# A change to a kernel

A Trainium2 kernel in raw Bass. Each change is traced through the code before it is run; then its result is given, and at the end why.

## The inputs

From the reference program:

~~~python
D_MODEL = 1024
BATCH = 1
SEQ = 256
DEPTH = 1
DEC_BATCH = 8
DEC_SEQ = 4
PAST_LEN = 2048
PAGE_SIZE = 128
POOL_WINDOWS = (2, 4, 8, 16)
POOL_GROUPS = 4
POOL_GROUP_DIM = D_MODEL // 8
D_POOL = POOL_GROUPS * POOL_GROUP_DIM
POOL_BUF = 16 - 1
RET_HEADS = 4
RET_DK = D_MODEL // 8
RET_DV = D_MODEL // 4
D_RET_K = RET_HEADS * RET_DK
D_RET_V = RET_HEADS * RET_DV
RET_CHUNK = 128
ROPE_BASE = 10000.0
IN_WIDTHS = (D_POOL, D_RET_K, D_RET_K, D_RET_V, D_RET_V, D_MODEL, D_MODEL)
D_IN = D_POOL + 2 * D_RET_K + 2 * D_RET_V + 2 * D_MODEL
N_EXPERTS = 64
TOP_K = 8
N_GROUPS = 8
TOPK_GROUPS = 4
D_EXPERT = D_MODEL // 4
ROUTED_SCALE = 2.5
N_MOD = 6
EPS = 1e-6
kernel_name = "hybrid_pool_retention_moe_decode_step"
_drawn_inputs = setup_inputs
def setup_inputs(seed: int = 0) -> dict:
    key = jax.random.key(seed)
    ks = jax.random.split(key, 32)
    nrm = jax.random.normal
    f32 = jnp.float32
    inp = {
        "x_prompt": nrm(ks[0], (BATCH, SEQ, D_MODEL), f32),
        "x_sample": nrm(ks[1], (DEC_BATCH, DEC_SEQ, D_MODEL), f32),
        "c_prompt": nrm(ks[2], (BATCH, D_MODEL), f32),
        "c_sample": nrm(ks[3], (DEC_BATCH, D_MODEL), f32),
        "state_pool": nrm(ks[4], (DEPTH, DEC_BATCH, POOL_BUF, D_POOL), f32),
        "state_ret": 0.5 * nrm(ks[5], (DEPTH, DEC_BATCH, RET_HEADS, RET_DK, RET_DV), f32),
        "w_ada": 0.5 * D_MODEL ** -0.5 * nrm(ks[6], (DEPTH, D_MODEL, N_MOD * D_MODEL), f32),
        "b_ada": 0.01 * nrm(ks[7], (DEPTH, N_MOD * D_MODEL), f32),
        "g_norm1": 1.0 + 0.01 * nrm(ks[8], (DEPTH, D_MODEL), f32),
        "w_in": D_MODEL ** -0.5 * nrm(ks[9], (DEPTH, D_MODEL, D_IN), f32),
        "w_pool_group": POOL_GROUP_DIM ** -0.5 * nrm(ks[10], (DEPTH, POOL_GROUPS, POOL_GROUP_DIM, POOL_GROUP_DIM), f32),
        "pool_scale": 1.0 + 0.1 * nrm(ks[11], (DEPTH, D_POOL), f32),
        "w_branch_pool": D_POOL ** -0.5 * nrm(ks[12], (DEPTH, D_POOL, D_MODEL), f32),
        "w_branch_ret": D_RET_V ** -0.5 * nrm(ks[13], (DEPTH, D_RET_V, D_MODEL), f32),
        "w_out": D_MODEL ** -0.5 * nrm(ks[14], (DEPTH, D_MODEL, D_MODEL), f32),
        "g_norm2": 1.0 + 0.01 * nrm(ks[15], (DEPTH, D_MODEL), f32),
        "w_router": D_MODEL ** -0.5 * nrm(ks[16], (DEPTH, D_MODEL, N_EXPERTS), f32),
        "b_router": 0.01 * nrm(ks[17], (DEPTH, N_EXPERTS), f32),
        "w_exp_gate": D_MODEL ** -0.5 * nrm(ks[18], (DEPTH, N_EXPERTS, D_MODEL, D_EXPERT), f32),
        "w_exp_up": D_MODEL ** -0.5 * nrm(ks[19], (DEPTH, N_EXPERTS, D_MODEL, D_EXPERT), f32),
        "w_exp_down": D_EXPERT ** -0.5 * nrm(ks[20], (DEPTH, N_EXPERTS, D_EXPERT, D_MODEL), f32),
        "w_sh_gate": D_MODEL ** -0.5 * nrm(ks[21], (DEPTH, D_MODEL, D_EXPERT), f32),
        "w_sh_up": D_MODEL ** -0.5 * nrm(ks[22], (DEPTH, D_MODEL, D_EXPERT), f32),
        "w_sh_down": D_EXPERT ** -0.5 * nrm(ks[23], (DEPTH, D_EXPERT, D_MODEL), f32),
        "g_final": 1.0 + 0.01 * nrm(ks[24], (D_MODEL,), f32),
    }
    return inp
def setup_inputs(seed=0):
    import zlib
    import numpy as np
    out = dict(_drawn_inputs(seed))
    spreads = {}
    factors = {}
    for name, (base, spread) in spreads.items():
        noise = np.random.default_rng([zlib.crc32(name.encode()), seed]).standard_normal(out[name].shape)
        drawn = base * np.exp(spread * noise) if base else spread * noise
        out[name] = __import__('jax').numpy.asarray(drawn.astype(out[name].dtype))
    for name, factor in factors.items():
        out[name] = (out[name] * factor).astype(out[name].dtype)
    return out
~~~

## The kernel

This version passes the check below. Parts that the changes do not touch are left out, as marked.

~~~python
from contextlib import ExitStack
import numpy as np
import concourse.bass as bass
from concourse import mybir
ALU = mybir.AluOpType
ACT = mybir.ActivationFunctionType
F32 = mybir.dt.float32
F32R = mybir.dt.float32r
I32 = mybir.dt.int32
AX_X = mybir.AxisListType.X
P = 128
D = 1024
KD = D // P
SEQ, DEC_B, DEC_L = 256, 8, 4
NS = DEC_B * DEC_L
T = SEQ + NS
TOK = [(0, P), (P, P), (SEQ, NS)]
PAST = 2048
WINDOWS = (2, 4, 8, 16)
PB = 15
G = 4
DV = 256
CHUNK = 128
NMOD = 6
NSEQ = 1 + DEC_B
CQ = 32
AC = 4 * 512
E = 64
NG, EG = 8, 8
DE = 256
SCALE_OUT = 2.5
EPS = 1e-6
BC = 512
RING = 3
LOW = -1e30
C_ID, C_SWAP, C_ONES = 0, P, 2 * P
C_COS = 3 * P
C_SIN = C_COS + T
C_INTRA = C_SIN + T
C_QDEC = C_INTRA + G * P
C_INTRAS = C_QDEC + G * (CHUNK + NS)
C_ICNT = C_INTRAS + G * NS
C_KDEC = C_ICNT + G * 16
C_KDECS = C_KDEC + G
C_ROWB = C_KDECS + G
C_UP = C_ROWB + DEC_B
C_SLOT = C_UP + P
C_ENUM = C_SLOT + P
C_OVER = C_ENUM + 1
C_FULL = C_OVER + 40
C_QUAD = C_FULL + 4
C_TIE = C_QUAD + 9
C_TIECOL = C_TIE + E
C_RANK = C_TIECOL + 1
C_CAP = C_RANK + E
NC_COLS = C_TIE
NC_ALL = C_CAP + E
C = 64
KEY0 = 1000.0
FIXED = 4
N_LH = 7
HEAVY = N_LH + 1
LIGHT = 4 * N_LH
MID = E - FIXED - HEAVY - LIGHT
F_LH = FIXED
F_H = F_LH + 5 * N_LH
F_M = F_H + 1
UNIT = {"light": (4, 32), "mid": (2, 64), "heavy": (1, 128)}
MAX_OVER = 36
NCH = E + 40
MIN_Q, MAX_Q = MID // 4, (MID + MAX_OVER) // 4
Z_U, Z_Q, Z_K, Z_G, Z_A, Z_B = 0, 4, 8, 12, 20, 28
NZ = 36
V_ADA, V_G1, V_G2, V_GF, V_PS = 0, 48, 56, 64, 72
NV = 76
def entry_ranks():
    r = np.zeros(E)
    r[0:FIXED] = np.arange(FIXED)
    heavy, mid, light = FIXED, FIXED + HEAVY, FIXED + HEAVY + MID
    for t in range(N_LH):
        r[F_LH + 5 * t:F_LH + 5 * t + 4] = light + 4 * t + np.arange(4)
        r[F_LH + 5 * t + 4] = heavy + t
    r[F_H] = heavy + N_LH
    r[F_M:E] = mid + np.arange(MID)
    return r
def entry_caps(r):
    cap = np.full(E, 64.0)
    cap[(r >= FIXED) & (r < FIXED + HEAVY)] = 128.0
    cap[r >= E - LIGHT] = 32.0
    return cap
def log_decays():
    f = np.float32
    return np.log(f(1.0) - np.power(f(2.0), f(-5.0) - np.arange(G, dtype=f))).astype(f)
def shape_constants():
# ... lines 95 to 100 left out
    pos = np.concatenate([np.arange(SEQ), np.tile(PAST + np.arange(DEC_L), DEC_B)]).astype(f)
# ... lines 102 to 132 left out
def bcast(ap, at, n):
    wide = ap.unsqueeze(at)
    shape = list(wide.shape)
    shape[at] = n
    return wide.broadcast_to(shape)
def build(nc, consts, x_prompt, x_sample, c_prompt, c_sample, state_pool, state_ret, w_ada, b_ada, g_norm1,
# ... lines 139 to 144 left out
    with ExitStack() as ctx:
        def sb(name, shape):
            return ctx.enter_context(nc.sbuf_tensor(name, shape, F32))
        def sb_r(name, shape):
            return ctx.enter_context(nc.sbuf_tensor(name, shape, F32R))
        def sem(name):
            return ctx.enter_context(nc.semaphore(name))
        xT = sb("xT", [P, KD, T])
        hT = sb("hT", [P, KD, T])
        cst = sb("cst", [P, NC_COLS])
# ... lines 155 to 163 left out
        def mb(name, shape):
            return mixer.enter_context(nc.sbuf_tensor(name, shape, F32))
        ring = mb("ring", [P, RING, KD * BC])
        split = ExitStack()
        t_hi, t_lo = ([split.enter_context(nc.sbuf_tensor(f"t_{name}{j}", [P, KD, P], F32R)) for j in range(4)]
                      for name in ("hi", "lo"))
        x_hi = split.enter_context(nc.sbuf_tensor("x_hi", [P, KD, T], F32R))
        x_lo = split.enter_context(nc.sbuf_tensor("x_lo", [P, KD, T], F32R))
        split.close()
        S = mb("S", [P, G, DEC_B, DV])
        scratch = mb("scratch", [P, 5100])
        v = mb("v", [P, 3, D])
        zT = mb("zT", [P, NZ, T])
# ... lines 177 to 193 left out
        sh_gu = shared.enter_context(nc.sbuf_tensor("sh_gu", [P, 2, KD, DE], F32))
        sh_dn = shared.enter_context(nc.sbuf_tensor("sh_dn", [P, 2, D], F32))
# ... lines 196 to 213 left out
        ids = ctx.enter_context(nc.sbuf_tensor("ids", [1, NCH], I32))
        nquads = ctx.enter_context(nc.sbuf_tensor("nquads", [1, 2], I32))
        routing = ExitStack()
        def rb(name, shape):
            return routing.enter_context(nc.sbuf_tensor(name, shape, F32))
# ... lines 219 to 233 left out
        ident = cst[:, C_ID:C_ID + P]
# ... lines 235 to 239 left out
        vrow = scratch[:, 3072:3072 + P]
        crow = scratch[0:NSEQ, 3200:3200 + D]
        prow = sT[:, :, :].rearrange("p u t -> p (u t)")[0:DEC_B * PB, 0:G * P]
        LP, LS = SEQ + PB, DEC_L + PB
        PW = G * LP + G * DEC_B * LS
# ... lines 245 to 252 left out
        bank = [ctx.enter_context(nc.psum_tensor(f"bank{i}", [P, 512], F32)) for i in range(8)]
# ... lines 254 to 256 left out
            def __init__(self):
                self.n = 0
            def take(self, k=1):
                a = self.n
                self.n += k
                return a if k == 1 else range(a, a + k)
        def bk(ringno, n):
            return ringno * 4 + n % 4
        def fill_wait(pe, r, n, more=0):
            if isinstance(more, int) and n + 4 * more < 4:
                return
            pe.wait_ge(free[bk(r, n)], n // 4 + more)
        def read_wait(eng, r, n, more=0):
            eng.wait_ge(ready[bk(r, n)], n // 4 + 1 + more)
        def drain_wait(eng, r, n, more=0):
            eng.wait_ge(free[bk(r, n)], n // 4 + 1 + more)
        Z, Y = Tiles(), Tiles()
        z_x = Z.take(KD)
        z_vec = Z.take()
        z_n1 = Z.take()
        z_ara = [Z.take()]
        y_moda = [Y.take()]
        z_vt = Z.take(8)
        z_uqk = Z.take(12)
        z_swap = Z.take(8)
        z_v = Z.take(6)
        z_pool = Z.take()
# ... lines 284 to 305 left out
        Z_END, Y_END = Z.n, Y.n
# ... lines 307 to 309 left out
            def __init__(self):
                self.n = 0
                self.count = [0] * 8
            def on(self, b):
                self.count[b] += 1
                return b, self.count[b] - 1
            def take(self, k=1):
                got = [self.on((self.n + j) % 8) for j in range(k)]
                self.n += k
                return got[0] if k == 1 else got
        M = Fills()
# ... lines 321 to 335 left out
        B_GU, B_T, B_C = 0, 1, 2
        B_RING = (3, 4, 5, 6, 7)
# ... lines 338 to 357 left out
            def ring(self, k):
                got = [M.on(B_RING[(Turn.spin + j) % 5]) for j in range(k)]
                Turn.spin += k
                return got
            def entry_of(self, s):
                return self.entry + sum(UNIT[k][0] for k in self.kinds[:s])
            def follow(self, last):
                self.a_before, self.c_before = last.a, [last.c[-1], *self.c]
        def turn_before(f):
            return f[0], f[1] - per[f[0]]
        LH, MM = ("light", "heavy"), ("mid", "mid")
# ... lines 369 to 384 left out
        before = list(M.count)
# ... lines 386 to 395 left out
        def at(q, step, base):
            return base if q is None else q * step + base
        def slots_of(kind, s):
            return {"light": (0, 1, 2, 3), "mid": (2 * s, 2 * s + 1), "heavy": (4,)}[kind]
        def loads_of(turn, kind, q):
            if kind == "heavy":
                return at(q, 1, turn.nth_heavy + 1)
            return at(q, 1, turn.n + 1 - (turn.n > t_heavy.n))
        def later(f, q):
            return f[1] if q is None else q * per[f[0]] + f[1]
        def m_fill_wait(pe, f, q=None):
            if f[1] > 0:
                pe.wait_ge(mfree[f[0]], later(f, q))
        def m_read_wait(eng, f, q=None):
            eng.wait_ge(mready[f[0]], later((f[0], f[1] + 1), q))
        def m_drain_wait(eng, f, q=None):
            eng.wait_ge(mfree[f[0]], later((f[0], f[1] + 1), q))
        ld = {k: sem(f"loaded_{k}") for k in ("consts", "x", "small", "pool", "state", "wpg", "router", "tables")}
        ring_in = [sem(f"ring_in{i}") for i in range(RING)]
        stored = sem("stored")
        S_ = {}
        for name in ("eps", "ada_used", "xT_sq", "h1", "rot", "qd_s", "pm", "kbl", "osq", "sig_ab", "silu_g",
                     "gated", "merged", "x1_sq", "h2", "router_set", "x2_sq", "yT", "gates_s", "yh_s", "sg_s", "xh_s", "y_staged",
                     "tile_hi", "tile_lo", "x_hi", "x_lo",
# ... lines 420 to 422 left out
        N_ADA_A, N_UQK, N_V, N_FM, N_ADA_B = 4, 3, 2, 6, 8
# ... lines 424 to 435 left out
        N_TILES = 4 * (N_V + N_UQK + N_FM)
        TILES_PER_TURN = 4 * RING
        def raw_tile(t):
            return wblk(N_ADA_A + t // 4)[:, :, t % 4 * P:(t % 4 + 1) * P]
        last_fill.update({n_br + j: (0, z_r[4 * j + 3]) for j in range(2)})
        last_fill.update({n_wo + j: (0, z_m[4 * j + 3]) for j in range(2)})
        def slot(n):
            return n % RING
        def wblk(n):
            return ring[:, slot(n), :].rearrange("p (k c) -> p k c", k=KD)
        def arrived(pe, n, more=0):
            pe.wait_ge(ring_in[slot(n)], 16 * (n // RING + 1) + more)
        def slabs(n):
            return ring[:, slot(n), :].rearrange("p (k c) -> p k c", k=2)
        def ada_slabs(g, j):
            return wada.rearrange("(k p) c -> p k c", p=P)[:, 2 * j:2 * j + 2, bass.ds(AC * g, AC)]
        def cols(w, c0):
            return w.rearrange("(k p) c -> p k c", p=P)[:, :, bass.ds(c0, BC)]
# ... lines 454 to 457 left out
        def strided(ap):
            return ap.rearrange("p (q k) -> p k q", k=KD)
        def grouped(ap, c):
            return ap.rearrange("p (k q) -> p k q", k=KD)[:, :, 64 * c:64 * c + 64]
        rat = [0]
        def part(n):
            rat[0] += n
            return rwork[:, rat[0] - n:rat[0]]
        def by_token(n):
            return part(3 * n).rearrange("p (t e) -> p t e", t=3)
# ... lines 468 to 477 left out
        def table(at_, n):
            return ctab[:, at_ - C_TIE:at_ - C_TIE + n]
        N_FRONT_STORES = 1 + 2 + 1 + G
        block = ctx.enter_context(nc.Block())
        def load_turns(eng, less=0):
            eng.wait_ge(S_["chunks_s"], 2)
            return eng.value_load(nquads[0:1, less:less + 1], min_val=MIN_Q - less, max_val=MAX_Q - less)
        @block.sync
        def _(sp):
            sp.dma_start(xin[:, 0:2, :], x_prompt[0].rearrange("(t p) d -> p t d", p=P)).then_inc(ld["x"], 16)
            sp.dma_start(xin[0:NS, 2, :], x_sample.rearrange("b l d -> (b l) d")).then_inc(ld["x"], 16)
            sp.dma_start(cst[:, :], consts[:, 0:NC_COLS]).then_inc(ld["consts"], 16)
            sp.dma_start(crow[0:1, :], c_prompt).then_inc(ld["small"], 16)
            sp.dma_start(crow[1:NSEQ, :], c_sample).then_inc(ld["small"], 16)
            for row, src, n in ((V_ADA, b_ada, 48), (V_G1, g_norm1, 8), (V_G2, g_norm2, 8), (V_PS, pool_scale, 4)):
                sp.dma_start(vrow[row:row + n, :], src[0].rearrange("(r c) -> r c", c=P)).then_inc(ld["small"], 16)
            sp.dma_start(vrow[V_GF:V_GF + 8, :], g_final.rearrange("(r c) -> r c", c=P)).then_inc(ld["small"], 16)
            def used(n):
                if n in last_fill:
                    read_wait(sp, *last_fill[n])
                if n in ada_count:
                    sp.wait_ge(S_["ada_used"], ada_count[n])
                if N_ADA_A <= n <= n_adab:
                    sp.wait_ge(S_["tile_lo"], 4 * (n - N_ADA_A + 1))
            def stream(n, src):
                if n >= RING:
                    used(n - RING)
                sp.dma_start(slabs(n) if n < N_ADA_A or n_adab <= n < n_bp else wblk(n), src)\
                  .then_inc(ring_in[slot(n)], 16)
            def load_gate_up(dst, wg, wu, arrive):
                sp.dma_start(dst[:, 0, :, :], wg).then_inc(arrive, 16)
                sp.dma_start(dst[:, 1, :, :], wu).then_inc(arrive, 16)
            def routed(e):
                return (w_exp_gate[0, bass.ds(e, 1)].rearrange("a (p k) f -> p (a k) f", p=P),
                        w_exp_up[0, bass.ds(e, 1)].rearrange("a (p k) f -> p (a k) f", p=P),
                        w_exp_down[0, bass.ds(e, 1)].rearrange("a (p f) d -> p (a f) d", p=P))
            for j in range(N_ADA_A):
                stream(j, ada_slabs(0, j))
            sp.dma_start(prow, state_pool[0].rearrange("b r c -> (b r) c")).then_inc(ld["pool"], 16)
            for j in range(N_V):
                stream(n_v + j, cols(win, BC * (N_UQK + j)))
            for j in range(N_UQK):
                stream(n_uqk + j, cols(win, BC * j))
            sp.dma_start(wpg[:, :, :], w_pool_group[0].rearrange("g c d -> c g d")).then_inc(ld["wpg"], 16)
            sp.dma_start(wrt[:, :, :], w_router[0].rearrange("(k p) e -> p k e", p=P)).then_inc(ld["router"], 16)
            sp.dma_start(brow[:, :], bcast(b_router[0], 0, P)).then_inc(ld["router"], 16)
            for j in range(N_FM):
                stream(n_fm + j, cols(win, BC * (N_UQK + N_V + j)))
            sp.dma_start(new_pool_sample[0, :, 0:PB - DEC_L, :], state_pool[0, :, DEC_L:PB, :]).then_inc(stored, 16)
            for j in range(N_ADA_B):
                if j == RING:
                    read_wait(sp, 0, z_fm[-1])
                    sp.wait_ge(S_["tile_lo"], N_TILES + 4)
                    for h in range(G):
                        sp.dma_start(S[:, h, :, :], state_ret[0, :, h].rearrange("b d e -> d b e"))\
                          .then_inc(ld["state"], 16)
                stream(n_adab + j, ada_slabs(1 + j // 4, j % 4))
            used(n_bp - RING)
            sp.dma_start(ring[:, slot(n_bp), :].rearrange("p (k c) -> p k c", k=G),
                         w_branch_pool[0].rearrange("(k p) c -> p k c", p=P)).then_inc(ring_in[slot(n_bp)], 16)
            for n in z_tail:
                drain_wait(sp, 0, n)
            sp.dma_start(new_pool_prompt[0, 0], ptail[0:PB, 0, :]).then_inc(stored, 16)
            sp.dma_start(new_pool_sample[0, :, PB - DEC_L:PB, :],
# ... lines 542 to 549 left out
            for j in range(2):
                stream(n_wo + j, cols(w_out[0], BC * j))
            drain_wait(sp, 1, y_s1[G - 1])
            sp.dma_start(new_ret_prompt[0, 0].rearrange("h d e -> d h e"), SP0[:, :, :]).then_inc(stored, 16)
            for h in range(G):
                for n in y_ss[h]:
                    drain_wait(sp, 1, n)
                sp.dma_start(new_ret_sample[0, :, h].rearrange("b d e -> d b e"), S[:, h, :, :]).then_inc(stored, 16)
            sp.wait_ge(stored, 16 * N_FRONT_STORES)
            sp.dma_start(ctab[:, :], consts[0:E, C_TIE:NC_ALL]).then_inc(ld["tables"], 16)
            load_gate_up(w_gu[0], *routed(0)[0:2], gu_in[0])
            for j in range(2):
# ... lines 562 to 568 left out
            def expert(entry):
                return routed(sp.value_load(ids[0:1, bass.ds(entry, 1)], min_val=0, max_val=E - 1))
            def load_down(j, wd):
                sp.dma_start(w_dn[j][:, :, :], wd).then_inc(dn_in[j], 16)
# ... lines 573 to 631 left out
        def _(pe):
            def done(ins, r, n):
                ins.then_inc(ready[bk(r, n)], 1)
            def out(r, n):
                return bank[bk(r, n)]
            def sums(r, n, rows, arrive=None):
                fill_wait(pe, r, n)
                for k, row in enumerate(rows):
                    if arrive is not None:
                        pe.wait_ge(arrive, k + 1)
                    last = pe.matmul(out(r, n)[:, 0:T], ones, row, start=(k == 0), stop=(k == len(rows) - 1))
                done(last, r, n)
            def ada(n0, z, y):
                def turn(g):
                    fill_wait(pe, 1, y[g])
                    drain_wait(pe, 0, z[g])
                    for f in range(4):
                        last = pe.transpose(out(1, y[g])[:, f * P:(f + 1) * P], arow[:, g, f * P:(f + 1) * P], ident)
                    done(last, 1, y[g])
                for g in range(len(z)):
                    fill_wait(pe, 0, z[g])
                    for j in range(4):
                        n = n0 + 4 * g + j
                        arrived(pe, n)
                        for kk in range(2):
                            k = 2 * j + kk
                            for c in range(4):
                                last = pe.matmul(out(0, z[g])[c * CQ:(c + 1) * CQ, :], cT[:, k, :],
                                                 slabs(n)[:, kk, c * BC:(c + 1) * BC], start=(k == 0), stop=(k == KD - 1))
                        if j < 3:
                            last.then_inc(S_["ada_used"], 1)
                    done(last, 0, z[g])
                    if g > 0:
                        turn(g - 1)
                turn(len(z) - 1)
            def feature_major(z0, w, srcT, kt=KD, nf=4, more=0):
                for f in range(nf):
                    fill_wait(pe, 0, z0 + f, more)
                    for k in range(kt):
                        last = pe.matmul(out(0, z0 + f)[:, 0:T], w[:, k, f * P:(f + 1) * P], srcT[:, k, :],
                                         start=(k == 0), stop=(k == kt - 1))
                    done(last, 0, z0 + f)
            pe.wait_ge(ld["consts"], 16)
            pe.wait_ge(ld["x"], 32)
            for k in range(KD):
                n = z_x[k]
                fill_wait(pe, 0, n)
                for t, (t0, w) in enumerate(TOK):
                    last = pe.transpose(out(0, n)[:, t0:t0 + w], xin[0:w, t, k * P:(k + 1) * P], ident[0:w, 0:w])
                done(last, 0, n)
            pe.wait_ge(ld["small"], 16 * 7)
            fill_wait(pe, 0, z_vec)
            pe.transpose(out(0, z_vec)[:, 0:NV], vrow[0:NV, :], ident[0:NV, 0:NV])
            for k in range(KD):
                last = pe.transpose(out(0, z_vec)[:, P + k * NSEQ:P + (k + 1) * NSEQ],
                                    crow[:, k * P:(k + 1) * P], ident[0:NSEQ, 0:NSEQ])
            done(last, 0, z_vec)
            sums(0, z_n1, [zT[:, k, :] for k in range(KD)], S_["xT_sq"])
            drain_wait(pe, 0, z_vec)
            ada(0, z_ara, y_moda)
            def projected(z, t, more=0):
                fill_wait(pe, 0, z, more)
                pe.wait_ge(S_["tile_lo"], t + 1 + more * 4)
                for k in range(KD):
                    if t == 0:
                        pe.wait_ge(S_["x_lo"], k + 1)
                    pe.matmul(out(0, z)[:, 0:T], t_hi[t % 4][:, k, :], x_hi[:, k, :], start=(k == 0), stop=False)
                    pe.matmul(out(0, z)[:, 0:T], t_hi[t % 4][:, k, :], x_lo[:, k, :], start=False, stop=False)
                    last = pe.matmul(out(0, z)[:, 0:T], t_lo[t % 4][:, k, :], x_hi[:, k, :], start=False,
                                     stop=(k == KD - 1))
                done(last, 0, z)
            for j, z in enumerate([*z_vt, *z_uqk]):
                projected(z, j)
            for j in range(8):
                fill_wait(pe, 0, z_swap[j])
                drain_wait(pe, 0, z_uqk[4 + j])
                done(pe.matmul(out(0, z_swap[j])[:, 0:T], swap, zT[:, Z_Q + j, :], start=True, stop=True), 0, z_swap[j])
            for j in range(N_V):
                for t, (t0, w) in enumerate(TOK):
                    n = z_v[3 * j + t]
                    fill_wait(pe, 0, n)
                    for f in range(4):
                        last = pe.transpose(out(0, n)[0:w, f * P:(f + 1) * P], zT[:, Z_G + 4 * j + f, t0:t0 + w],
                                            ident)
                    done(last, 0, n)
            pe.wait_ge(ld["pool"], 16)
            fill_wait(pe, 0, z_pool)
            for g in range(G):
                last = pe.transpose(out(0, z_pool)[:, g * 120:(g + 1) * 120], prow[:, g * P:(g + 1) * P],
                                    ident[0:120, 0:120])
            done(last, 0, z_pool)
            for t, (t0, w) in enumerate([(SEQ - PB, PB), (SEQ, NS)]):
                fill_wait(pe, 0, z_tail[t])
                for g in range(G):
                    last = pe.transpose(out(0, z_tail[t])[0:w, g * P:(g + 1) * P], zT[:, Z_U + g, t0:t0 + w], ident)
                done(last, 0, z_tail[t])
            pe.wait_ge(S_["rot"], 8)
            for t, (t0, w) in enumerate(TOK):
                fill_wait(pe, 0, z_kt[t])
                for h in range(G):
                    last = pe.transpose(out(0, z_kt[t])[0:w, h * P:(h + 1) * P], zT[:, Z_K + h, t0:t0 + w], ident)
# ... lines 733 to 736 left out
            ada(n_adab, z_arb, y_modb)
            pe.wait_ge(ld["wpg"], 16)
            for g in range(G):
                fill_wait(pe, 0, z_pg[g])
                pe.wait_ge(S_["pm"], g + 1)
                done(pe.matmul(out(0, z_pg[g])[:, 0:T], wpg[:, g, :], zT[:, Z_U + g, :], start=True, stop=True),
                     0, z_pg[g])
            for n in z_v:
                drain_wait(pe, 0, n)
            for n in z_kt:
                drain_wait(pe, 0, n)
            def scores(h):
                n = y_sc[h]
                fill_wait(pe, 1, n)
                for t, (t0, w) in enumerate(TOK):
                    last = pe.matmul(out(1, n)[0:w, t0:t0 + w], zT[:, Z_K + h, t0:t0 + w], zT[:, Z_Q + h, t0:t0 + w],
                                     start=True, stop=True)
                done(last, 1, n)
            def state_step(n, h, c):
                fill_wait(pe, 1, n)
                done(pe.matmul(out(1, n)[:, 0:DV], ktok[:, c, h * P:(h + 1) * P], v[:, c, h * DV:(h + 1) * DV],
                               start=True, stop=True), 1, n)
            def head_sums(h):
                pe.wait_ge(S_["osq"], h + 1)
                sums(1, y_hn[h], [hT[:, 4 + 2 * (h % 2) + et, :] for et in range(2)])
            for h in range(G + 1):
# ... lines 763 to 765 left out
                if h == 0:
                    pe.wait_ge(ld["state"], 16 * G)
                    pe.wait_ge(S_["qd_s"], G)
                    pe.wait_ge(S_["kbl"], 1)
                    continue
                g = h - 1
                drain_wait(pe, 1, y_sc[g])
                drain_wait(pe, 1, y_s0[g])
                for et in range(2):
                    n = z_o[g][et]
                    e0 = g * DV + et * P
                    o = out(0, n)
                    fill_wait(pe, 0, n)
                    pe.matmul(o[:, 0:P], v[:, 0, e0:e0 + P], sT[:, g % 2, 0:P], start=True, stop=True)
                    pe.matmul(o[:, P:SEQ], v[:, 1, e0:e0 + P], sT[:, g % 2, P:SEQ], start=True, stop=False)
# ... lines 781 to 790 left out
                for bp in range(DEC_B // 2):
                    n = y_ss[g][bp]
                    fill_wait(pe, 1, n)
                    for u in range(2):
                        last = pe.matmul(out(1, n)[:, u * DV:(u + 1) * DV], kblk[:, 2 * bp + u, g * P:(g + 1) * P],
# ... lines 796 to 818 left out
            def filled(ins, n):
                ins.then_inc(mready[n[0]], 1)
            def mout(n):
                return bank[n[0]]
# ... lines 823 to 831 left out
            def shared_gate_up(i):
                m, f = divmod(i, 2)
                m_fill_wait(pe, m_sgu[i])
                for k in range(KD):
                    last = pe.matmul(mout(m_sgu[i])[:, 0:T], sh_gu[:, m, k, f * P:(f + 1) * P],
                                     hT[:, k, :], start=(k == 0), stop=(k == KD - 1))
                filled(last, m_sgu[i])
# ... lines 839 to 895 left out
            def gather(n, c, width, q=None):
                m_fill_wait(pe, n, q)
                for k in range(2):
                    f0 = (2 * c + k) * P
                    o = mout(n)[:, k * width:(k + 1) * width]
                    for t in range(2):
                        pe.matmul(o, xh[:, t, f0:f0 + P], oh[:, t, 0:width], start=(t == 0), stop=False)
                        pe.matmul(o, xl[:, t, f0:f0 + P], oh[:, t, 0:width], start=False, stop=False)
                    last = pe.matmul(o, xs[:, f0:f0 + P], oh[:, 2, 0:width], start=False, stop=True)
                filled(last, n)
            def scatter(fills, ks, buf, q):
                for k in ks:
                    m_fill_wait(pe, fills[k], q)
                    pe.matmul(mout(fills[k])[:, 0:T], yh[:, k * P:(k + 1) * P], pt[buf][:, :], start=True, stop=False)
                    filled(pe.matmul(mout(fills[k])[:, 0:T], yl[:, k * P:(k + 1) * P], pt[buf][:, :],
                                     start=False, stop=True), fills[k])
# ... lines 912 to 984 left out
                for t, (t0, w) in enumerate(TOK):
                    n = m_y[3 * c + t]
                    m_fill_wait(pe, n, turns)
                    for k in range(4):
                        last = pe.transpose(mout(n)[0:w, k * P:(k + 1) * P], hT[:, 4 * c + k, t0:t0 + w], ident)
                    filled(last, n)
        @block.gpsimd
        def _(pool):
            with pool.Fori(0, (N_TILES + 4) // TILES_PER_TURN) as i:
                for t in range(TILES_PER_TURN):
                    pool.wait_ge(S_["tile_hi"], i * TILES_PER_TURN + (t + 1))
                    pool.tensor_tensor(t_lo[t % 4][:, :, :], raw_tile(t), t_hi[t % 4][:, :, :].bitcast(F32), ALU.subtract)\
                        .then_inc(S_["tile_lo"], 1)
        @block.scalar
        def _(act):
            def copy(dst, src, **kw):
                return act.activation(dst, src, ACT.Copy, **kw)
            def src(r, n):
                return bank[bk(r, n)]
            def freed(ins, r, n):
                ins.then_inc(free[bk(r, n)], 1)
            def root(r, n, mean_of, dst):
                read_wait(act, r, n)
                act.wait_ge(S_["eps"], 1)
                freed(act.activation(dst, src(r, n)[:, 0:T], ACT.Sqrt, scale=1.0 / mean_of, bias=eps_col[:, 0:1]), r, n)
            def ada_rows(z):
                for g, n in enumerate(z):
                    read_wait(act, 0, n)
                    freed(copy(arow[:, g, :], src(0, n)[:, :]), 0, n)
            for k in range(KD):
                read_wait(act, 0, z_x[k])
                freed(copy(xT[:, k, :], src(0, z_x[k])[:, 0:T]), 0, z_x[k])
            root(0, z_n1, D, rstd[:, :])
            ada_rows(z_ara)
            def tile_high(t, turn=0):
                if t % 4 == 0:
                    arrived(act, N_ADA_A + t // 4, turn * 16)
                copy(t_hi[t % 4][:, :, :], raw_tile(t)).then_inc(S_["tile_hi"], 1)
            for t in range(4):
                tile_high(t)
            for k in range(KD):
                act.wait_ge(S_["h1"], k + 1)
                copy(x_hi[:, k, :], hT[:, k, :]).then_inc(S_["x_hi"], 1)
            for t, n in enumerate([*z_vt, *z_uqk]):
                read_wait(act, 0, n)
                freed(copy(zT[:, Z_G + t if t < 8 else Z_U + t - 8, :], src(0, n)[:, 0:T]), 0, n)
                tile_high(t + 4)
            for j in range(N_V):
                for t, (t0, w) in enumerate(TOK):
                    n = z_v[3 * j + t]
# ... lines 1035 to 1049 left out
            for n in z_fm[-4:]:
                drain_wait(act, 0, n)
            act.activation(zT[:, Z_A:Z_A + 16, :], zT[:, Z_A:Z_A + 16, :], ACT.Sigmoid).then_inc(S_["sig_ab"], 1)
            act.activation(zT[:, Z_G:Z_G + 8, :], zT[:, Z_G:Z_G + 8, :], ACT.Silu).then_inc(S_["silu_g"], 1)
# ... lines 1054 to 1057 left out
            for h in range(G):
# ... lines 1059 to 1064 left out
                for et in range(2):
                    drain_wait(act, 0, z_o[h][et])
                    last = act.activation(hT[:, 4 + 2 * (h % 2) + et, :], zT[:, (Z_Q, Z_K)[et] + h, :], ACT.Square)
                last.then_inc(S_["osq"], 1)
# ... lines 1069 to 1072 left out
            def msrc(n):
                return bank[n[0]]
            def mfreed(ins, n):
                ins.then_inc(mfree[n[0]], 1)
# ... lines 1077 to 1092 left out
            def slots_in(n, c, width, q=None):
                m_read_wait(act, n, q)
                mfreed(copy(xsel[:, 2 * c:2 * c + 2, 0:width],
                            msrc(n)[:, 0:2 * width].rearrange("p (k s) -> p k s", k=2)), n)
# ... lines 1097 to 1129 left out
        def _(dve):
            chain = [0]
            def link(ins):
                chain[0] += 1
                ins.then_inc(dve_chain, 1)
                dve.wait_ge(dve_chain, chain[0])
            def src(r, n):
                return bank[bk(r, n)]
            def freed(ins, r, n):
                ins.then_inc(free[bk(r, n)], 1)
            def toks(ap):
                return ap.rearrange("p k (b l) -> p k b l", b=DEC_B)
            def normed(sums_at):
                drain_wait(dve, *sums_at)
                link(dve.reciprocal(rstd[:, :], rstd[:, :]))
                link(dve.tensor_tensor(hT[:, :, :], xT[:, :, :], bcast(rstd[:, :], 1, KD), ALU.mult))
            def modulation_scale(gs, g_at, scale):
                link(dve.scalar_tensor_tensor(gs[:, :, :], modT[:, scale:scale + KD, :], 1.0,
                                              bcast(vecT[:, g_at:g_at + KD], 2, NSEQ), ALU.add, ALU.mult))
            def modulate(gs, shift, modulated):
                hs = toks(hT[:, :, SEQ:T])
                link(dve.tensor_tensor(hs, hs, bcast(gs[:, :, 1:NSEQ], 3, DEC_L), ALU.mult))
                dve.tensor_tensor(hs, hs, bcast(modT[:, shift:shift + KD, 1:NSEQ], 3, DEC_L), ALU.add)
                for k in range(KD):
                    dve.tensor_scalar(hT[:, k, 0:SEQ], hT[:, k, 0:SEQ], gs[:, k, 0:1], modT[:, shift + k, 0:1],
                                      ALU.mult, ALU.add).then_inc(modulated, 1)
            def mod_rows(y, g):
                read_wait(dve, 1, y)
                by_block = lambda ap: ap.rearrange("p (c f) s -> p c f s", c=4)
                rows = slice(16 * g, 16 * g + 16)
                freed(dve.tensor_tensor(by_block(modT[:, rows, :]),
                                        src(1, y)[:, :].rearrange("p (f c s) -> p c f s", f=4, c=4)[:, :, :, 0:NSEQ],
                                        by_block(bcast(vecT[:, V_ADA + 16 * g:V_ADA + 16 * g + 16], 2, NSEQ)),
                                        ALU.add), 1, y)
            dve.memset(eps_col[:, :], EPS).then_inc(S_["eps"], 1)
            dve.memset(cT[:, :, NSEQ:CQ], 0.0)
            for k in range(KD):
                drain_wait(dve, 0, z_x[k])
                dve.tensor_tensor(zT[:, k, :], xT[:, k, :], xT[:, k, :], ALU.mult).then_inc(S_["xT_sq"], 1)
            read_wait(dve, 0, z_vec)
            link(dve.tensor_copy(vecT[:, :], src(0, z_vec)[:, 0:NV]))
            freed(dve.tensor_copy(cT[:, :, 0:NSEQ], src(0, z_vec)[:, P:P + KD * NSEQ].rearrange("p (k s) -> p k s", s=NSEQ)),
                  0, z_vec)
            normed((0, z_n1))
            mod_rows(y_moda[0], 0)
            drain_wait(dve, 1, y_moda[0])
            modulation_scale(gs1, V_G1, KD)
            modulate(gs1, 0, S_["h1"])
            for k in range(KD):
                dve.wait_ge(S_["x_hi"], k + 1)
                dve.tensor_tensor(x_lo[:, k, :], hT[:, k, :], x_hi[:, k, :].bitcast(F32), ALU.subtract)\
                   .then_inc(S_["x_lo"], 1)
            rt = qd[:, :, :].rearrange("p h c -> p (h c)")
            for j in range(8):
                q = zT[:, Z_Q + j, :]
                read_wait(dve, 0, z_swap[j])
                dve.tensor_tensor(rt[:, 0:T], q, cst[:, C_COS:C_COS + T], ALU.mult)
                freed(dve.tensor_tensor(rt[:, T:2 * T], src(0, z_swap[j])[:, 0:T], cst[:, C_SIN:C_SIN + T], ALU.mult),
                      0, z_swap[j])
                drain_wait(dve, 0, z_swap[j])
                dve.tensor_tensor(q, rt[:, 0:T], rt[:, T:2 * T], ALU.add).then_inc(S_["rot"], 1)
                dve.wait_ge(S_["rot"], j + 1)
# ... lines 1192 to 1195 left out
            for t, (t0, w) in enumerate(TOK):
                read_wait(dve, 0, z_kt[t])
                dst, dec = (ktok[:, t, :], C_KDEC) if t < 2 else (ktoks, C_KDECS)
                last = dve.tensor_tensor(dst.rearrange("p (h d) -> p h d", h=G),
                                         src(0, z_kt[t])[0:w, :].rearrange("p (h d) -> p h d", h=G),
                                         bcast(cst[0:w, dec:dec + G], 2, P), ALU.mult)
                freed(last, 0, z_kt[t])
            drain_wait(dve, 0, z_kt[2])
            read_wait(dve, 0, z_fm[-1])
            link(dve.memset(extp[:, :, 0:PB], 0.0))
            dve.tensor_copy(extp[:, :, PB:LP], zT[:, Z_U:Z_U + G, 0:SEQ])
            for g in range(G):
                if g == 0:
                    drain_wait(dve, 0, z_pool)
                dve.tensor_copy(exts[:, g, :, 0:PB], stT[:, g, :].rearrange("p (b r) -> p b r", b=DEC_B))
                last = dve.tensor_copy(exts[:, g, :, PB:LS], zT[:, Z_U + g, SEQ:T].rearrange("p (b l) -> p b l", b=DEC_B))
# ... lines 1212 to 1246 left out
            for g in range(2):
                drain_wait(dve, 1, y_modb[g])
            def masked(h):
                n = y_sc[h]
                read_wait(dve, 1, n)
                dve.tensor_tensor(sT[:, h % 2, 0:SEQ].rearrange("p (c q) -> p c q", c=2),
                                  src(1, n)[:, 0:SEQ].rearrange("p (c q) -> p c q", c=2),
                                  bcast(cst[:, C_INTRA + h * P:C_INTRA + (h + 1) * P], 1, 2), ALU.mult)
                freed(dve.tensor_tensor(sT[0:NS, h % 2, SEQ:T], src(1, n)[0:NS, SEQ:T],
                                        cst[0:NS, C_INTRAS + h * NS:C_INTRAS + (h + 1) * NS], ALU.mult), 1, n)
                read_wait(dve, 1, y_s0[h])
                freed(dve.tensor_copy(SP0[:, h, :], src(1, y_s0[h])[:, 0:DV]), 1, y_s0[h])
            def under_gate(h):
                dve.wait_ge(S_["silu_g"], 1)
                drain_wait(dve, 1, y_hn[h])
                u = zT[:, Z_U + h, :]
                link(dve.reciprocal(u, u))
                gg = zT[:, Z_G + 2 * h:Z_G + 2 * h + 2, :]
                link(dve.tensor_tensor(gg, gg, bcast(u, 1, 2), ALU.mult))
                for et in range(2):
                    o = zT[:, (Z_Q, Z_K)[et] + h, :]
                    g_ = zT[:, Z_G + 2 * h + et, :]
                    last = dve.tensor_tensor(g_, g_, o, ALU.mult)
                last.then_inc(S_["gated"], 1)
            for h in range(G + 1):
                if h < G:
                    masked(h)
                if h > 0:
                    g = h - 1
                    read_wait(dve, 1, y_s1[g])
                    drain_wait(dve, 1, y_s0[g])
                    freed(dve.scalar_tensor_tensor(SP0[:, g, :], SP0[:, g, :], s_dec[g], src(1, y_s1[g])[:, 0:DV],
                                                   ALU.mult, ALU.add), 1, y_s1[g])
# ... lines 1280 to 1294 left out
            for j in range(KD):
                read_wait(dve, 0, z_r[j])
                b = zT[:, Z_B + j, :]
                freed(dve.tensor_tensor(b, b, src(0, z_r[j])[:, 0:T], ALU.mult), 0, z_r[j])
                drain_wait(dve, 0, z_r[j])
                drain_wait(dve, 0, z_a[j])
                dve.tensor_tensor(zT[:, Z_A + j, :], zT[:, Z_A + j, :], b, ALU.add).then_inc(S_["merged"], 1)
            def residual(z, k, gate, last_sem):
                read_wait(dve, 0, z)
                m = src(0, z)
                tmp = zT[:, 8 + k, SEQ:T]
                dve.scalar_tensor_tensor(xT[:, k, 0:SEQ], m[:, 0:SEQ], modT[:, gate + k, 0:1], xT[:, k, 0:SEQ],
                                         ALU.mult, ALU.add)
                freed(dve.tensor_tensor(tmp.rearrange("p (b l) -> p b l", b=DEC_B),
                                        m[:, SEQ:T].rearrange("p (b l) -> p b l", b=DEC_B),
                                        bcast(modT[:, gate + k, 1:NSEQ], 2, DEC_L), ALU.mult), 0, z)
                drain_wait(dve, 0, z)
                link(dve.tensor_tensor(xT[:, k, SEQ:T], xT[:, k, SEQ:T], tmp, ALU.add))
                dve.tensor_tensor(zT[:, k, :], xT[:, k, :], xT[:, k, :], ALU.mult).then_inc(last_sem, 1)
# ... lines 1314 to 1357 left out
            def msrc(n):
                return bank[n[0]]
            def mfreed(ins, n):
                ins.then_inc(mfree[n[0]], 1)
            def shared_rows(f):
                m_drain_wait(dve, m_sgu[f])
                m_read_wait(dve, m_sgu[2 + f])
                mfreed(dve.tensor_tensor(hidS[:, f, :], sgS[:, f, :], msrc(m_sgu[2 + f])[:, 0:T], ALU.mult), m_sgu[2 + f])
# ... lines 1366 to 1447 left out
            def gated_one_hot(kind, entry, s, built):
                dve.wait_ge(S_["oh_s"], built)
                ne, ns = UNIT[kind]
                ones_ = oh[:, :, s * P:(s + 1) * P].bitcast(F32)
                dve.tensor_tensor(ohg[:, :, :].rearrange("p t (j s) -> p t j s", j=ne),
                                  ones_.rearrange("p t (j s) -> p t j s", j=ne),
                                  bcast(gatec[:, :, bass.ds(entry, ne)], 3, ns), ALU.mult).then_inc(S_["ohg_s"], 1)
            def add_up(fills, ks, q):
                for k in ks:
                    m_read_wait(dve, fills[k], q)
                    mfreed(dve.tensor_tensor(acc[:, k, :], acc[:, k, :], msrc(fills[k])[:, 0:T], ALU.add), fills[k])
# ... lines 1459 to 1514 left out
_INS = ["x_prompt", "x_sample", "c_prompt", "c_sample", "state_pool", "state_ret", "w_ada", "b_ada", "g_norm1",
        "w_in", "w_pool_group", "pool_scale", "w_branch_pool", "w_branch_ret", "w_out", "g_norm2", "w_router",
        "b_router", "w_exp_gate", "w_exp_up", "w_exp_down", "w_sh_gate", "w_sh_up", "w_sh_down", "g_final"]
_OUTS = [(1, SEQ, D), (DEC_B, DEC_L, D), (1, 1, PB, 512), (1, 1, G, P, DV), (1, DEC_B, PB, 512), (1, DEC_B, G, P, DV)]
def kernel(**inputs):
# ... lines 1520 to 1523 left out
    args = [nc.dram_tensor("consts", arrays["consts"].shape, F32, kind="ExternalInput").ap()]
    for name in _INS:
        arrays[f"in_{name}"] = np.ascontiguousarray(inputs[name])
        args.append(nc.dram_tensor(f"in_{name}", arrays[f"in_{name}"].shape, F32, kind="ExternalInput").ap())
    for i, shape in enumerate(_OUTS):
        args.append(nc.dram_tensor(f"out_{i}", shape, F32, kind="ExternalOutput").ap())
# ... lines 1530 to 1533 left out
~~~

## The check

Each version is built for the chip and then run in the instruction-level simulator with its race detector on. The run must end, and the outputs must be finite and agree with the reference within bounds. A version can fail by a data race, a semaphore race, a deadlock, NaN or inf, wrong values, a read of memory that it has not written, or a refusal by the build. The simulator fills memory that was never written with NaN and refuses most reads of bytes that still belong to an earlier tile. The race detector takes semaphore waits and drains, with what follows from them, as order. Queue order serves between TensorE's matmuls and transposes, except in the row-tile case below; on another engine it does not order a compute instruction's write after an earlier compute instruction's read, whatever the distance. It also counts as data races, when nothing orders them, two engines on one PSUM bank and 32-partition quadrant, reads included; two matmuls from different row tiles of one tiling mode into one bank and quadrant; and two Pool instructions in which different Q7 cores both read or both write the same 16 partitions, the cores being counted from each operand's start partition. A wait on an engine's compute instruction covers its earlier compute instructions. Most reads of SBUF or PSUM bytes last written under another tensor's name are refused, padding included.

## Change 1, to the kernel above

~~~diff
--- before.py
+++ after.py
@@ -271,10 +271,10 @@
         def drain_wait(eng, r, n, more=0):
             eng.wait_ge(free[bk(r, n)], n // 4 + 1 + more)
         Z, Y = Tiles(), Tiles()
+        z_vec = Z.take()
         z_x = Z.take(KD)
-        z_vec = Z.take()
+        z_ara = [Z.take()]
         z_n1 = Z.take()
-        z_ara = [Z.take()]
         y_moda = [Y.take()]
         z_vt = Z.take(8)
         z_uqk = Z.take(12)
@@ -484,11 +484,11 @@
             return eng.value_load(nquads[0:1, less:less + 1], min_val=MIN_Q - less, max_val=MAX_Q - less)
         @block.sync
         def _(sp):
+            sp.dma_start(cst[:, 0:C_COS], consts[:, 0:C_COS]).then_inc(ld["consts"], 16)
+            sp.dma_start(crow[0:1, :], c_prompt).then_inc(ld["small"], 16)
+            sp.dma_start(crow[1:NSEQ, :], c_sample).then_inc(ld["small"], 16)
             sp.dma_start(xin[:, 0:2, :], x_prompt[0].rearrange("(t p) d -> p t d", p=P)).then_inc(ld["x"], 16)
             sp.dma_start(xin[0:NS, 2, :], x_sample.rearrange("b l d -> (b l) d")).then_inc(ld["x"], 16)
-            sp.dma_start(cst[:, :], consts[:, 0:NC_COLS]).then_inc(ld["consts"], 16)
-            sp.dma_start(crow[0:1, :], c_prompt).then_inc(ld["small"], 16)
-            sp.dma_start(crow[1:NSEQ, :], c_sample).then_inc(ld["small"], 16)
             for row, src, n in ((V_ADA, b_ada, 48), (V_G1, g_norm1, 8), (V_G2, g_norm2, 8), (V_PS, pool_scale, 4)):
                 sp.dma_start(vrow[row:row + n, :], src[0].rearrange("(r c) -> r c", c=P)).then_inc(ld["small"], 16)
             sp.dma_start(vrow[V_GF:V_GF + 8, :], g_final.rearrange("(r c) -> r c", c=P)).then_inc(ld["small"], 16)
@@ -513,6 +513,7 @@
                         w_exp_down[0, bass.ds(e, 1)].rearrange("a (p f) d -> p (a f) d", p=P))
             for j in range(N_ADA_A):
                 stream(j, ada_slabs(0, j))
+            sp.dma_start(cst[:, C_COS:NC_COLS], consts[:, C_COS:NC_COLS]).then_inc(ld["consts"], 16)
             sp.dma_start(prow, state_pool[0].rearrange("b r c -> (b r) c")).then_inc(ld["pool"], 16)
             for j in range(N_V):
                 stream(n_v + j, cols(win, BC * (N_UQK + j)))
@@ -641,7 +642,7 @@
                         pe.wait_ge(arrive, k + 1)
                     last = pe.matmul(out(r, n)[:, 0:T], ones, row, start=(k == 0), stop=(k == len(rows) - 1))
                 done(last, r, n)
-            def ada(n0, z, y):
+            def ada(n0, z, y, between=None):
                 def turn(g):
                     fill_wait(pe, 1, y[g])
                     drain_wait(pe, 0, z[g])
@@ -660,6 +661,8 @@
                                                  slabs(n)[:, kk, c * BC:(c + 1) * BC], start=(k == 0), stop=(k == KD - 1))
                         if j < 3:
                             last.then_inc(S_["ada_used"], 1)
+                        if j == 1 and between is not None:
+                            between()
                     done(last, 0, z[g])
                     if g > 0:
                         turn(g - 1)
@@ -672,6 +675,13 @@
                                          start=(k == 0), stop=(k == kt - 1))
                     done(last, 0, z0 + f)
             pe.wait_ge(ld["consts"], 16)
+            pe.wait_ge(ld["small"], 16 * 7)
+            fill_wait(pe, 0, z_vec)
+            pe.transpose(out(0, z_vec)[:, 0:NV], vrow[0:NV, :], ident[0:NV, 0:NV])
+            for k in range(KD):
+                last = pe.transpose(out(0, z_vec)[:, P + k * NSEQ:P + (k + 1) * NSEQ],
+                                    crow[:, k * P:(k + 1) * P], ident[0:NSEQ, 0:NSEQ])
+            done(last, 0, z_vec)
             pe.wait_ge(ld["x"], 32)
             for k in range(KD):
                 n = z_x[k]
@@ -679,16 +689,8 @@
                 for t, (t0, w) in enumerate(TOK):
                     last = pe.transpose(out(0, n)[:, t0:t0 + w], xin[0:w, t, k * P:(k + 1) * P], ident[0:w, 0:w])
                 done(last, 0, n)
-            pe.wait_ge(ld["small"], 16 * 7)
-            fill_wait(pe, 0, z_vec)
-            pe.transpose(out(0, z_vec)[:, 0:NV], vrow[0:NV, :], ident[0:NV, 0:NV])
-            for k in range(KD):
-                last = pe.transpose(out(0, z_vec)[:, P + k * NSEQ:P + (k + 1) * NSEQ],
-                                    crow[:, k * P:(k + 1) * P], ident[0:NSEQ, 0:NSEQ])
-            done(last, 0, z_vec)
-            sums(0, z_n1, [zT[:, k, :] for k in range(KD)], S_["xT_sq"])
             drain_wait(pe, 0, z_vec)
-            ada(0, z_ara, y_moda)
+            ada(0, z_ara, y_moda, lambda: sums(0, z_n1, [zT[:, k, :] for k in range(KD)], S_["xT_sq"]))
             def projected(z, t, more=0):
                 fill_wait(pe, 0, z, more)
                 pe.wait_ge(S_["tile_lo"], t + 1 + more * 4)
@@ -988,13 +990,6 @@
                     for k in range(4):
                         last = pe.transpose(mout(n)[0:w, k * P:(k + 1) * P], hT[:, 4 * c + k, t0:t0 + w], ident)
                     filled(last, n)
-        @block.gpsimd
-        def _(pool):
-            with pool.Fori(0, (N_TILES + 4) // TILES_PER_TURN) as i:
-                for t in range(TILES_PER_TURN):
-                    pool.wait_ge(S_["tile_hi"], i * TILES_PER_TURN + (t + 1))
-                    pool.tensor_tensor(t_lo[t % 4][:, :, :], raw_tile(t), t_hi[t % 4][:, :, :].bitcast(F32), ALU.subtract)\
-                        .then_inc(S_["tile_lo"], 1)
         @block.scalar
         def _(act):
             def copy(dst, src, **kw):
@@ -1020,11 +1015,12 @@
                 if t % 4 == 0:
                     arrived(act, N_ADA_A + t // 4, turn * 16)
                 copy(t_hi[t % 4][:, :, :], raw_tile(t)).then_inc(S_["tile_hi"], 1)
-            for t in range(4):
-                tile_high(t)
+            tile_high(0)
             for k in range(KD):
                 act.wait_ge(S_["h1"], k + 1)
                 copy(x_hi[:, k, :], hT[:, k, :]).then_inc(S_["x_hi"], 1)
+            for t in range(1, 4):
+                tile_high(t)
             for t, n in enumerate([*z_vt, *z_uqk]):
                 read_wait(act, 0, n)
                 freed(copy(zT[:, Z_G + t if t < 8 else Z_U + t - 8, :], src(0, n)[:, 0:T]), 0, n)
@@ -1163,22 +1159,30 @@
                                         ALU.add), 1, y)
             dve.memset(eps_col[:, :], EPS).then_inc(S_["eps"], 1)
             dve.memset(cT[:, :, NSEQ:CQ], 0.0)
-            for k in range(KD):
-                drain_wait(dve, 0, z_x[k])
-                dve.tensor_tensor(zT[:, k, :], xT[:, k, :], xT[:, k, :], ALU.mult).then_inc(S_["xT_sq"], 1)
             read_wait(dve, 0, z_vec)
             link(dve.tensor_copy(vecT[:, :], src(0, z_vec)[:, 0:NV]))
             freed(dve.tensor_copy(cT[:, :, 0:NSEQ], src(0, z_vec)[:, P:P + KD * NSEQ].rearrange("p (k s) -> p k s", s=NSEQ)),
                   0, z_vec)
+            for k in range(KD):
+                drain_wait(dve, 0, z_x[k])
+                dve.tensor_tensor(zT[:, k, :], xT[:, k, :], xT[:, k, :], ALU.mult).then_inc(S_["xT_sq"], 1)
             normed((0, z_n1))
             mod_rows(y_moda[0], 0)
             drain_wait(dve, 1, y_moda[0])
             modulation_scale(gs1, V_G1, KD)
             modulate(gs1, 0, S_["h1"])
+            def tile_low(t, turn=0):
+                dve.wait_ge(S_["tile_hi"], turn * TILES_PER_TURN + (t + 1))
+                dve.tensor_tensor(t_lo[t % 4][:, :, :], raw_tile(t), t_hi[t % 4][:, :, :].bitcast(F32), ALU.subtract)\
+                   .then_inc(S_["tile_lo"], 1)
+            tile_low(0)
             for k in range(KD):
                 dve.wait_ge(S_["x_hi"], k + 1)
                 dve.tensor_tensor(x_lo[:, k, :], hT[:, k, :], x_hi[:, k, :].bitcast(F32), ALU.subtract)\
                    .then_inc(S_["x_lo"], 1)
+            for t in range(1, 24):
+                tile_low(t)
+            dve.wait_ge(ld["consts"], 32)
             rt = qd[:, :, :].rearrange("p h c -> p (h c)")
             for j in range(8):
                 q = zT[:, Z_Q + j, :]
@@ -1201,6 +1205,9 @@
                                          bcast(cst[0:w, dec:dec + G], 2, P), ALU.mult)
                 freed(last, 0, z_kt[t])
             drain_wait(dve, 0, z_kt[2])
+            with dve.Fori(0, N_FM // RING) as i:
+                for j in range(TILES_PER_TURN):
+                    tile_low(24 + j, i)
             read_wait(dve, 0, z_fm[-1])
             link(dve.memset(extp[:, :, 0:PB], 0.0))
             dve.tensor_copy(extp[:, :, PB:LP], zT[:, Z_U:Z_U + G, 0:SEQ])
~~~

### Trace

1. The hunks in order.
   - Tile numbers: `z_vec`, `z_x`, `z_ara` and `z_n1` are renumbered on ring 0 (banks 0-3).
   - SP head: `cst[:, 0:C_COS]`, `crow`, then `xin`; all of `small` still precedes the ada slabs.
   - SP: a second constants DMA follows the four ada streams, on `ld["consts"]`.
   - `ada` gains `between`, called after j == 1.
   - PE: the `z_vec` transposes move ahead of `z_x`; `sums` moves inside `ada`.
   - The Pool block is removed.
   - ACT: `tile_high(0)` comes before the `x_hi` copies, tiles 1-3 after them.
   - DVE: the `z_vec` copies precede the squares. `tile_low` takes over `t_lo`/`tile_lo`, in 1 + 23 calls and then `dve.Fori(0, N_FM // RING)` of 12. A wait for `ld["consts"]` >= 32 is added.

2. Renumbering. Before: z_x 0-7, z_vec 8, z_n1 9, z_ara 10. After: z_vec 0, z_x 1-8, z_ara 9, z_n1 10. Both end at 11, so z_vt still starts at 11 (bank 3) and every later number is unchanged.
   - Bank 0 holds n = 0 (z_vec), 4 (z_x[3]), 8 (z_x[7]).
   - Bank 1 holds 1, 5, 9 (z_ara).
   - Bank 2 holds 2, 6, 10 (z_n1).
   - Bank 3 holds 3, 7, then 11.

3. Can a wait on `free[0]` be met by the wrong increment? DVE frees z_vec and ACT frees z_x[3]. PE fills z_x[3] only after `fill_wait` sees free[0] >= 1, and ACT frees it only after ready[0] >= 2. So increment 1 is DVE's and increment 2 is ACT's on every schedule. `drain_wait(pe, 0, z_vec)` now waits for 1, which only z_vec supplies. The `cT` memset is earlier on DVE than the freeing copy, so PE's `cT` reads are covered.

4. z_n1 inside z_ara. PE opens z_ara in bank 1 after free[1] >= 2 and runs slabs 0 and 1. It then fills bank 2 (free[2] >= 2), completes z_n1, and returns to bank 1 with `start` false. Does the inner start clear the outer partial sum? The Trainium skill's PSUM page limits the clear to the bank being written, and these are banks 2 and 1. The four 32-row outputs of `ada` each start once, at k == 0, in their own quadrant. The partial sum survives.

5. Deadlock around `between`. PE waits for `xT_sq` up to 8. DVE reaches the squares after ready[0] >= 1, which PE signalled before z_x, and each square needs ACT's copy of z_x[k]. ACT needs only PE's z_x fills. ACT then runs `root`, which needs z_n1 ready and `eps`, and then `ada_rows`. PE finishes z_n1 before z_ara, matching ACT's order. SP's stream(3) needs `used(0)`, which `ada_used` after j == 0 satisfies ahead of `between`. No cycle.

6. Two increments on `ld["consts"]`. Could PE's wait for 16 be met by a mix of both DMAs' partial increments? The second DMA is issued after `stream(3, ...)`. With RING = 3 that calls `used(0)`, waiting on `S_["ada_used"]`. The `ada_count` table is left out, but slab 0 is released by the first j < 3 increment. That increment is on a PE matmul that comes after `pe.wait_ge(ld["consts"], 16)`. So the second DMA starts only once that wait has passed, and 16 then meant the first DMA alone. DVE's 32 is the full total. This closes provided no left-out line waits for 16 later.

7. Constants before arrival. PE uses `ident`, `ones` and `swap`, at columns 0, 128 and 256. C_COS = 3 * P = 384, so all three are in the first part. DVE's first printed table read is C_COS in the rotation, after the wait for 32. Its C_KDEC, C_INTRA and ICNT uses follow on the same queue. PE reads of later columns would come after `rot`, which DVE raises after that wait. ACT's middle lines are left out; its printed lines read no `cst`.

8. Aliases. `split` is closed before S and `scratch` are allocated. Its 32,768 B of tiles lie over S (32,768 B), and `x_hi`, `x_lo` (9,216 B each) lie over scratch words 0-4607. `vrow` and `crow` occupy 3072-4223, inside `x_lo`. `x_lo` is written by DVE, which passed z_vec's read wait before that. `x_hi` is written after `h1`, later than every xin transpose. `tile_high(0)` touches only bytes over S, which is loaded after `tile_lo` reaches N_TILES + 4. No live name is overwritten.

9. Tile counts. N_TILES = 4 * 11 = 44, and Pool made (44 + 4) / 12 = 4 turns, 48 tiles. DVE makes 1 + 23 + 2 * 12 = 48, so SP's wait for 48 is met. In the Fori, `tile_low(24 + j, i)` waits for 25 at i = 0, j = 0; for 37 at i = 1, j = 0; and for 48 at the end. `raw_tile(24)` is block 10, slot 1; `raw_tile(35)` is block 12, slot 0. One turn later the blocks are 13-15, in the same slots 1, 2, 0. The indices agree.

10. First tiles. ACT writes tile 0 once block 4 has arrived (ring_in[1] >= 32); SP issues it after `used(1)`. DVE takes tile 0 after `h1`, then x_lo k after x_hi k. PE's projected(0) needs tile_lo 1 and x_lo 8. Tiles 1-3 follow the x_hi copies on ACT, and DVE comes to them after x_lo. All progress.

11. Middle trip, tile 12. ACT makes tile_high(12) after reading projected 8. PE did 8 after tile_lo >= 9, so DVE has finished with t_hi[0] before ACT rewrites it. DVE rewrites t_lo[0] only after tile_hi >= 13, hence after PE finished projected 8. That chain also orders DVE's write of t_lo[0] after its write for tile 8. Nothing rests on queue order.

12. Does DVE's early blocking starve someone? It holds the rotation until tile 23, whose high part needs projected 19 read. PE's swap transposes come after all 20 projections anyway. Block 9 (tiles 20-23) needs `used(6)`, tile_lo >= 12. No cycle.

13. Second half. DVE enters the Fori after z_kt[2] is drained. PE's feature projections come after z_kt on its queue; tiles 20-23 already have low parts. Tile 24's high part follows the first of these. SP's block 13 needs tile_lo 28, 14 needs 32, 15 needs 36, 16 needs 40; each of the first three precedes the tiles it brings. PE and ACT lines here are partly left out, but DVE formerly went from z_kt to waiting on `z_fm[-1]`. Hence nothing before `z_fm[-1]` can have relied on later DVE work.

14. Ring release. SP reloads a slot after tile_lo, which still implies both the high and the low read. The removed Pool block held only the `tile_hi` waits, all reproduced. `ring` and `t_hi` are legal DVE SBUF inputs, start on partition 0, and `t_lo` as F32R is the same form as the existing `x_lo` subtraction.

15. DVE program form. `link` counts in Python, and no `link` sits in the Fori body, so `dve_chain` values stay right. After the loop, `extp` is written behind `read_wait(dve, 0, z_fm[-1])`, which ends PE's x_hi and x_lo reads.

16. Weighing. No certain fault was found. The riskiest new access is the second constants DMA sharing its semaphore with PE's wait for 16; `stream(3)`'s `used(0)` closes it. Next is `t_lo` reuse on DVE, closed by `read_wait(act, 0, n)` before `tile_high(t + 4)`. The forecast is a pass, with residual doubt in the left-out ACT lines.

Verdict before the run: it passes the check (chance of passing: 86 in 100).

### Result

The version passed the check. It also gave the right result on a Trainium2 chip.

## Why change 1 passed

A near version deadlocked:

~~~text
DeadlockException: Deadlock detected!
simulate(): machine quiescent with 49 timeline(s) still parked — deadlock:
  core 0 I-3471: parked on SemWait { wait: SyncWait { sync_type: semaphore, id: 100, ant_name: Some("ready0"), wait_mode: sem_ge_imm, wait_value: Some(2), wait_reg: None }, receive_overhead_ns: 8 }
  core 0 I-4066: parked on SemWait { wait: SyncWait { sync_type: semaphore, id: 108, ant_name: Some("free0"), wait_mode: sem_ge_imm, wait_value: Some(2), wait_reg: None }, receive_overhead_ns: 7 }
[cut]
~~~

From that version to this one:

~~~diff
--- before.py
+++ after.py
@@ -1160,11 +1160,11 @@
             dve.memset(eps_col[:, :], EPS).then_inc(S_["eps"], 1)
             dve.memset(cT[:, :, NSEQ:CQ], 0.0)
-            for k in range(KD):
-                drain_wait(dve, 0, z_x[k])
-                dve.tensor_tensor(zT[:, k, :], xT[:, k, :], xT[:, k, :], ALU.mult).then_inc(S_["xT_sq"], 1)
             read_wait(dve, 0, z_vec)
             link(dve.tensor_copy(vecT[:, :], src(0, z_vec)[:, 0:NV]))
             freed(dve.tensor_copy(cT[:, :, 0:NSEQ], src(0, z_vec)[:, P:P + KD * NSEQ].rearrange("p (k s) -> p k s", s=NSEQ)),
                   0, z_vec)
+            for k in range(KD):
+                drain_wait(dve, 0, z_x[k])
+                dve.tensor_tensor(zT[:, k, :], xT[:, k, :], xT[:, k, :], ALU.mult).then_inc(S_["xT_sq"], 1)
             normed((0, z_n1))
             mod_rows(y_moda[0], 0)
~~~

The weakest place is bank 0 at the start. After renumbering, `z_vec` is tile 0 and `z_x[3]` is tile 4, so they share it. PE's `fill_wait` for `z_x[3]` needs `free0` >= 1, and only DVE's `freed(...)` copy of `z_vec` supplies that. The copy needs only `read_wait(dve, 0, z_vec)`, `ready0` >= 1, which PE signals before any `z_x` fill. With the copy ahead of the squares, PE goes on, ACT copies `z_x[3]`, and DVE's drain wait is met.

The near version had the squares first. DVE passes k = 0, 1, 2 (banks 1, 2, 3) and stops at `drain_wait(dve, 0, z_x[3])`, which is `free0` >= 2. PE waits for `free0` >= 1, ACT for `ready0` >= 2. The message shows a wait for `ready0` >= 2 (likely ACT's I-3471) and one for `free0` >= 2 (likely DVE's I-4066). PE's park is likely in the cut part.

The kernel before the change had the squares first too. There `z_x` was 0 to 7 and `z_vec` was 8, so no `z_x` fill waited on DVE's copy.

The rule comes from the code: a fill waits for the previous tile of its bank, so an engine must free that tile before it waits for anything that depends on the next one. The deadlock message agrees with it.

The trace in hindsight. The forecast was right. Step 5 decided it, with "DVE reaches the squares after ready[0] >= 1, which PE signalled before z_x", together with step 3, which gave increment 1 of `free[0]` to DVE and increment 2 to ACT. Step 16 ranked the shared `consts` semaphore as riskiest; the near run shows that the copy-before-squares order was at least as tight.

Step 12 is false in "PE's swap transposes": the code runs `pe.matmul(out(0, z_swap[j])[:, 0:T], swap, ...)`. Its order claim stands. Step 7 swaps two columns: `C_ID, C_SWAP, C_ONES = 0, P, 2 * P` puts `swap` at 128 and `ones` at 256. Its conclusion stands, since all three lie below `C_COS`. Steps 6, 7 and 13 leaned on left-out lines (`ada_count`, other users of constants, middle ACT and PE lines); the pass settles those doubts for the checker, and the right result on the chip agrees.

To carry over. When tiles of a rotating bank ring are renumbered, list the new neighbours in each bank and check that each engine frees its earlier tile before waiting for anything that depends on the next fill of that bank.
